# A change to a kernel

A Trainium2 kernel in Tile. Each change is traced through the code before it is run; then its result is given, and at the end why.

## The inputs

From the reference program:

~~~python
D_MODEL = 2048
BATCH = 1
SEQ = 512
DEPTH = 2
N_MIXERS = 2
GRID_W = 64
N_META = 16
NORM_EPS = 1e-6
ATTN_HEADS = 16
ATTN_KV_HEADS = 8
ATTN_GROUP = ATTN_HEADS // ATTN_KV_HEADS
ATTN_HEAD_DIM = 128
ATTN_WIDTH = ATTN_HEADS * ATTN_HEAD_DIM
ATTN_KV_WIDTH = ATTN_KV_HEADS * ATTN_HEAD_DIM
ATTN_IN = 2 * ATTN_WIDTH + 2 * ATTN_KV_WIDTH
Q_BLOCK = 128
ROPE_THETA = 10000.0
ROPE_AXIS_DIM = ATTN_HEAD_DIM // 2
GLA_HEADS = 4
GLA_KEY_DIM = D_MODEL // 2
GLA_VALUE_DIM = D_MODEL
GLA_HEAD_K = GLA_KEY_DIM // GLA_HEADS
GLA_HEAD_V = GLA_VALUE_DIM // GLA_HEADS
GLA_GATE_RANK = 16
GLA_GATE_NORMALIZER = 16.0
GLA_CHUNK = 64
GLA_IN = 2 * GLA_KEY_DIM + 2 * GLA_VALUE_DIM + 2 * GLA_GATE_RANK
N_ATTN_LAYERS = (DEPTH + 1) // 2
N_GLA_LAYERS = DEPTH // 2
kernel_name = "hybrid_attn_gla_interleaved_encoder"
_drawn_inputs = setup_inputs
def setup_inputs(seed: int = 0) -> dict:
    key = jax.random.key(seed)
    ks = jax.random.split(key, 13)
    f32 = jnp.float32
    nrm = lambda k, shape, scale: jax.random.normal(k, shape, f32) * scale
    return {
        "x": nrm(ks[0], (BATCH, SEQ, D_MODEL), 1.0),
        "meta_tokens": nrm(ks[1], (N_META, D_MODEL), 1.0),
        "pre_norm": 1.0 + nrm(ks[2], (DEPTH, D_MODEL), 0.02),
        "post_norm": 1.0 + nrm(ks[3], (DEPTH, D_MODEL), 0.02),
        "attn_w_in": nrm(ks[4], (N_ATTN_LAYERS, D_MODEL, ATTN_IN), D_MODEL ** -0.5),
        "attn_q_norm": 1.0 + nrm(ks[5], (N_ATTN_LAYERS, ATTN_HEAD_DIM), 0.02),
        "attn_k_norm": 1.0 + nrm(ks[6], (N_ATTN_LAYERS, ATTN_HEAD_DIM), 0.02),
        "attn_w_out": nrm(ks[7], (N_ATTN_LAYERS, ATTN_WIDTH, D_MODEL), ATTN_WIDTH ** -0.5),
        "gla_w_in": nrm(ks[8], (N_GLA_LAYERS, D_MODEL, GLA_IN), D_MODEL ** -0.5),
        "gla_gk_up": nrm(ks[9], (N_GLA_LAYERS, 2, GLA_GATE_RANK, GLA_KEY_DIM), GLA_GATE_RANK ** -0.5),
        "gla_gk_bias": nrm(ks[10], (N_GLA_LAYERS, 2, GLA_KEY_DIM), 0.1),
        "gla_o_norm": 1.0 + nrm(ks[11], (N_GLA_LAYERS, GLA_HEAD_V), 0.02),
        "gla_w_out": nrm(ks[12], (N_GLA_LAYERS, GLA_VALUE_DIM, D_MODEL), GLA_VALUE_DIM ** -0.5),
    }
def setup_inputs(seed=0):
    import zlib
    import numpy as np
    out = dict(_drawn_inputs(seed))
    spreads = {}
    factors = {'attn_k_norm': 2.782, 'gla_o_norm': 4.811}
    for name, (base, spread) in spreads.items():
        noise = np.random.default_rng([zlib.crc32(name.encode()), seed]).standard_normal(out[name].shape)
        drawn = base * np.exp(spread * noise) if base else spread * noise
        out[name] = __import__('jax').numpy.asarray(drawn.astype(out[name].dtype))
    for name, factor in factors.items():
        out[name] = (out[name] * factor).astype(out[name].dtype)
    return out
~~~

## The kernel

This version passes the check below. Parts that the changes do not touch are left out, as marked.

~~~python
import heapq
from itertools import chain
from contextlib import ExitStack
import concourse.bass as bass
import concourse.tile as tile
from concourse import bass_utils, mybir
from concourse.masks import make_identity
from concourse._compat import with_exitstack
F32 = mybir.dt.float32
F32R = mybir.dt.float32r
I32 = mybir.dt.int32
AF = mybir.ActivationFunctionType
ALU = mybir.AluOpType
AX = mybir.AxisListType
PSUM = bass.MemoryType.PSUM
DRAM = bass.MemoryType.DRAM
P = 128
D = 2048
KT = D // P
SEQ = 512
META = 16
T = SEQ + META
HALF = T // 2
EPS = 1e-6
HALVES = ((0, HALF), (HALF, T))
REAL = ((0, SEQ),)
HEADS = 16
KV = 8
G_HEADS = 4
SCALE = 128 ** -0.5
AHEAD = 400
SLOTS = (2.8, 3.5, 3.5, 3.5, 3.5, 3.5, 3.5, 2.6)
class Clock:
    def __init__(self):
        self.t, self.n, self.heap = 0.0, 0, []
    def after(self, dt, fn):
        self.n += 1
        heapq.heappush(self.heap, (self.t + dt, self.n, fn))
    def pop(self):
        t, _, fn = heapq.heappop(self.heap)
        self.t = max(self.t, t)
        fn()
    def step(self, cost):
        end = self.t + cost
        while self.heap and self.heap[0][0] <= end:
            self.pop()
        self.t = max(self.t, end)
    def drive(self, gen):
        h = {"done": False}
        def go():
            try:
                dt = next(gen)
            except StopIteration:
                h["done"] = True
                return
            self.after(dt, go)
        self.after(0.0, go)
        return h
    def finish(self, *hs):
        while not all(h["done"] for h in hs):
            self.pop()
    def flush(self):
        while self.heap:
            self.pop()
# ... lines 65 to 70 left out
):
    nc = tc.nc
    V, A, G, PE = nc.vector, nc.scalar, nc.gpsimd, nc.tensor
    clk = Clock()
    def pool(stack, name, bufs=1, **kw):
        return stack.enter_context(tc.tile_pool(name=name, bufs=bufs, reuse_waits="tile", **kw))
    const = pool(ctx, "const")
    scratch = pool(ctx, "scratch", space=DRAM)
    upool = pool(ctx, "upool")
    wpool = pool(ctx, "wpool", 3)
    ps_p = pool(ctx, "ps_p", 3, space=PSUM)
    h0_d = scratch.tile([KT, P, T], F32, name="h0_d")
    og_d = scratch.tile([KT, P, T], F32, name="og_d")
    h1_d = scratch.tile([4, P, D], F32, name="h1_d")
    with tc.high_priority():
        A.preload_act_table_set("natural_log_exp_and_others")
    ident = const.tile([P, P], F32, name="ident")
    make_identity(nc, ident)
    ones = const.tile([P, P], F32, name="ones")
    V.memset(ones, 1.0)
    ones_r = const.tile([P, P], F32R, name="ones_r")
    V.tensor_copy(ones_r, ones)
    rows = const.tile([P, P], F32, name="rows")
    rows0 = const.tile([KT, P], F32, name="rows0")
    G.memset(rows, 0.0)
    cols = const.tile([P, P], F32, name="cols")
    nc.sync.dma_start(out=rows0, in_=pre_norm[0].rearrange("(r p) -> r p", p=P))
    def col(i):
        return cols[:, i:i + 1]
    PRE, POST, BIAS, ONORM, QN, KN = 0, 32, 64, 80, 84, 85
    uh = upool.tile([P, KT, T], F32R, name="uh")
    ul = upool.tile([P, KT, T], F32R, name="ul")
    def split(hi, lo, src):
        A.copy(hi, src)
        V.tensor_tensor(lo, src, hi.bitcast(F32), op=ALU.subtract)
    def rsqrt_inplace(t):
        A.activation(t, t, AF.Ln)
        A.activation(t, t, AF.Exp, scale=-0.5)
    def sigmoid(o, g):
        A.activation(o, g, AF.Exp, scale=-1.0)
        A.activation(o, o, AF.Ln, bias=1.0)
        A.activation(o, o, AF.Exp, scale=-1.0)
    def weights(src, ahead=AHEAD, queue=nc.sync):
        n = src.shape[-1]
        with tc.high_priority(ahead):
            raw = wpool.tile([P, 1024], F32, tag="wraw", name="wraw", bufs=2)
            hi = wpool.tile([P, 1024], F32R, tag="whi", name="whi")
            lo = wpool.tile([P, 1024], F32R, tag="wlo", name="wlo")
            queue.dma_start(out=raw.rearrange("p (k n) -> p k n", n=n), in_=src)
            split(hi, lo, raw)
        return hi.rearrange("p (k n) -> p k n", n=n), lo.rearrange("p (k n) -> p k n", n=n)
    def three(ps, wh, wl, k, a, b, first, last):
        PE.matmul(ps, wh, uh[:, k, a:b], start=first, stop=False)
        PE.matmul(ps, wh, ul[:, k, a:b], start=False, stop=False)
        PE.matmul(ps, wl, uh[:, k, a:b], start=False, stop=last)
    def project(src, c0, parts, evac, last_k=None):
        ws = [weights(src[:, k0:k0 + 8, c0:c0 + P]) for k0 in (0, 8)]
        for a, b in parts:
            ps = ps_p.tile([P, 512], F32, tag="pp", name="pp")[:, :b - a]
            for k in range(KT):
                wh, wl = ws[k // 8]
                three(ps, wh[:, k % 8], wl[:, k % 8], k, a, b, k == 0, k == KT - 1)
                clk.step(3 * (b - a + 7) / 2400)
                if last_k and (a, b) == parts[-1]:
                    last_k(k)
            evac(ps, a, b)
    def group(srcs, accs, extra, ahead=AHEAD, halves=0, units=None):
        units = units or {}
        order = [(k, p) for p in (0, 1) for k in range(halves)] + [(k, None) for k in range(halves, KT)]
        for k, part in order:
            for i, (src, c0, n) in enumerate(srcs):
                nk = 1024 // n
                if k % nk == 0 and (i, k // nk) not in units:
                    units[i, k // nk] = weights(src[:, k:k + nk, c0:c0 + n], ahead)
            extra(k, part)
            for ps, i, off, a, b in accs:
                if part is not None and (a, b) != HALVES[part]:
                    continue
                wh, wl = units[i, k // (1024 // srcs[i][2])]
                kk = k % (1024 // srcs[i][2])
                three(ps, wh[:, kk, off:off + P], wl[:, kk, off:off + P], k, a, b, k == 0, k == KT - 1)
                clk.step(3 * (b - a + 7) / 2400)
    w_in0 = attn_w_in[0].rearrange("(k p) n -> p k n", p=P)
    w_out0 = attn_w_out[0].rearrange("(k p) n -> p k n", p=P)
    w_in1 = gla_w_in[0].rearrange("(k p) n -> p k n", p=P)
    w_out1 = gla_w_out[0].rearrange("(k p) n -> p k n", p=P)
    TOK = [(t, t * P, P if t < 4 else META) for t in range(5)]
    l0 = ExitStack()
    ps0 = ExitStack()
    c0 = pool(l0, "c0")
    cos = c0.tile([P, T], F32, name="cos")
    sin = c0.tile([P, T], F32, name="sin")
    rrow = c0.tile([P, T], F32, name="rrow")
    erow = c0.tile([P, T], F32, name="erow")
    rcol = c0.tile([P, 5], F32, name="rcol")
    wk = pool(l0, "wk0", 2)
    def take(wcol):
        qw = wk.tile([P, T], F32, tag="qw", name="qw")
        sq = wk.tile([P, T], F32, tag="sq", name="sq", bufs=1)
        def evac(ps, a, b):
            A.activation(qw[:, a:b], ps, AF.Copy, scale=wcol)
            A.activation(sq[:, a:b], ps, AF.Square)
        return qw, sq, evac
    def rope(qw, sq, outs, ps_t):
        qs = wk.tile([P, T], F32, tag="qs", name="qs", bufs=1)
# ... lines 176 to 178 left out
        sh = wk.tile([P, T], F32R, tag="sh", name="sh", bufs=1)
        sl = wk.tile([P, T], F32R, tag="sl", name="sl", bufs=1)
        split(sh, sl, sq)
        f = sq
        G.tensor_tensor(qw, qw, cos, op=ALU.mult)
        G.tensor_tensor(qs, qs, sin, op=ALU.mult)
        def late():
            for a, b in HALVES:
                ps = ps_t.tile([P, 512], F32, tag="t", name="ssq")[:, :b - a]
                PE.matmul(ps, ones_r, sh[:, a:b], start=True, stop=False)
                PE.matmul(ps, ones_r, sl[:, a:b], start=False, stop=True)
                V.scalar_tensor_tensor(f[:, a:b], ps, 1.0 / P, erow[:, a:b], op0=ALU.mult, op1=ALU.add)
            rsqrt_inplace(f)
            V.tensor_tensor(qw, qw, qs, op=ALU.add)
            V.tensor_tensor(qw, qw, f, op=ALU.mult)
            for hi, lo, a, b in outs:
                split(hi, lo, qw[:, a:b])
        clk.after(3.7, late)
    def qk_tiles():
        kh = wk.tile([P, T], F32R, tag="kh", name="kh")
        kl = wk.tile([P, T], F32R, tag="kl", name="kl")
        qh = wk.tile([P, 2 * T], F32R, tag="qh", name="qh")
        ql = wk.tile([P, 2 * T], F32R, tag="ql", name="ql")
        outs = ([(kh, kl, 0, T)], [(qh[:, :T], ql[:, :T], 0, T)],
                [(qh[:, Q1:], ql[:, Q1:], 0, SEQ), (qh[:, T:Q1], ql[:, T:Q1], SEQ, T)])
        return (qh, ql, kh, kl), outs
# ... lines 205 to 208 left out
    ps_g = pool(st, "ps_g", space=PSUM)
    ps_t = pool(st, "ps_t", 2, space=PSUM)
    xt = sp.tile([P, 4, D], F32, name="xt")
    xm = sp.tile([META, D], F32, name="xm")
    xs = [xt[:, t] for t in range(4)] + [xm]
    x_v = x[0].rearrange("(t p) d -> p t d", p=P)
    def load_x(c, n):
        nc.sync.dma_start(out=xt[:, :, c:c + n], in_=x_v[:, :, c:c + n])
# ... lines 217 to 219 left out
    for i, (si, off) in enumerate(((0, 0), (1, 0), (1, P))):
        for j, (a, b) in enumerate(HALVES):
            n = 2 * i + j
            if n < 3:
                ps = ps_p.tile([P, 512], F32, tag="pp", name="pp")
            else:
                ps = ps_g.tile([P, 512], F32, name=f"g{n}")
# ... lines 227 to 229 left out
    with tc.high_priority():
        ct = accs[-1][0]
        PE.transpose(ct[:, :KT], rows0, ident[:KT, :KT])
        pre0 = sp.tile([P, KT], F32, name="pre0")
# ... lines 234 to 236 left out
    for src, r0, n in vec:
        flat = src.rearrange("a b c -> (a b c)") if len(src.shape) == 3 else src.rearrange("a b -> (a b)")
        nc.gpsimd.dma_start(out=rows[r0:r0 + n, :], in_=flat.rearrange("(r p) -> r p", p=P))
    def meta():
        mt = ps_t.tile([P, 512], F32, tag="t", name="mt")[:, :KT * META].rearrange("p (k m) -> p k m", m=META)
        for k in range(KT):
            PE.transpose(mt[:, k], xm[:, k * P:(k + 1) * P], ident[:META, :META])
        h0m = sp.tile([P, KT, META], F32, name="h0m")
        V.tensor_copy(h0m, mt)
        nc.gpsimd.dma_start(out=h0_d[:, :, SEQ:].rearrange("k p m -> p k m"), in_=h0m)
        um = sp.tile([P, KT, META], F32, name="um")
        V.tensor_tensor(um, h0m, pre0.unsqueeze(2).broadcast_to([P, KT, META]), op=ALU.mult)
        split(uh[:, :, SEQ:], ul[:, :, SEQ:], um)
    ss = sp.tile([P, 5], F32, name="ss")
    ssq = sp.tile([P, 5, 4], F32, name="ssq")
    V.memset(ssq, 1.0)
    def start_k(k):
        pt = ps_t.tile([P, 512], F32, tag="t", name="pt")
# ... lines 255 to 259 left out
        h0 = s2.tile([P, SEQ], F32, tag="h0", name="h0", bufs=6)
# ... lines 261 to 266 left out
    def square(q, t):
        n, c = TOK[t][2], q * 512
        junk = s2.tile([P, 512], F32, tag="h0", name="junk", bufs=6)
        V.scalar_tensor_tensor(junk[:n], xs[t][:, c:c + 512], 1.0, xs[t][:, c:c + 512],
                               op0=ALU.mult, op1=ALU.mult, accum_out=ssq[:n, t, q:q + 1])
    accs.sort(key=lambda acc: acc[3])
    def start(k, _):
        for at, c, n in ((0, 256, 256), (0, 512, 512), (2, 1024, 512), (5, 1536, 512)):
            if at == k:
                load_x(c, n)
                if c == 256:
                    nc.sync.dma_start(out=xm, in_=meta_tokens)
        if k == 0:
            start_k(0)
            clk.after(0.9, meta)
        if k + 1 < KT:
            start_k(k + 1)
    group([(w_in0, 2048, P), (w_in0, 0, 256)], accs, start, 0, units=unit0)
    ct = ps_t.tile([P, 512], F32, tag="t", name="ct")
    PE.transpose(ct[:, :P], rows, ident)
    V.tensor_copy(cols, ct[:, :P])
    first, first_outs = qk_tiles()
    def taken(i):
        qw, sq, evac = take(col(QN if i else KN))
        for j, ps, a, b in banks:
            if j == i:
                evac(ps, a, b)
        return qw, sq
    head0 = taken(0)
    V.reduce_sum(ss, ssq, axis=AX.X)
# ... lines 297 to 299 left out
    for t, c, n in TOK:
        dg = s2.tile([P, P], F32, tag="dg", name="dg")
        V.tensor_scalar(dg, ident, ss[:, t:t + 1], None, op0=ALU.mult)
        mrow = ps_t.tile([P, 512], F32, tag="t", name="mrow")[:, :n]
        PE.matmul(mrow, ones, dg[:, :n], start=True, stop=True)
        V.tensor_copy(rrow[:, c:c + n], mrow)
    V.tensor_scalar(erow, rrow, EPS, None, op0=ALU.mult)
# ... lines 307 to 316 left out
    ps_t = pool(ps0, "ps_t0", 2, space=PSUM)
    ps_o = pool(ps0, "ps_o", space=PSUM)
    NP = 3
    REP = 80
    pn_bufs = [pb.tile([P, T + REP], F32, name=f"pn{i}") for i in range(NP)]
    for t in pn_bufs:
        G.memset(t, 0.0)
    vm_bufs = [pb.tile([REP, P], F32R, name=f"vm{i}") for i in range(2)]
# ... lines 325 to 327 left out
    def values(g):
        vh = wa.tile([P, 4, P], F32R, tag="vh", name="vh")
        vl = wa.tile([P, 4, P], F32R, tag="vl", name="vl")
        vm = vm_bufs[g % 2]
        vt = wa.tile([P, T], F32, tag="vt", name="vt", bufs=1)
        project(w_in0, 3072 + g * P, HALVES, lambda ps, a, b: A.copy(vt[:, a:b], ps))
        def late():
            ps = ps_t.tile([P, 512], F32, tag="t", name="vps")
# ... lines 336 to 342 left out
            pm = ps_t.tile([P, 512], F32, tag="t", name="vpm")[:META, :P]
# ... lines 344 to 351 left out
    def qkv(g):
        qk, outs = qk_tiles()
        for i, c in enumerate((2048 + g * P, 2 * g * P, (2 * g + 1) * P)):
            qw, sq, evac = take(col(KN if i == 0 else QN))
            project(w_in0, c, HALVES, evac)
            rope(qw, sq, outs[i], ps_t)
        return qk, values(g)
    def gate(h, last_k=None):
        gr = wa.tile([P, T], F32, tag="gr", name="gr", bufs=1)
        project(w_in0, 4096 + h * P, HALVES,
                lambda ps, a, b: V.tensor_tensor(gr[:, a:b], ps, rrow[:, a:b], op=ALU.mult), last_k)
        gs = wa.tile([P, T], F32, tag="gs", name="gs", bufs=2)
        sigmoid(gs, gr)
        G.tensor_tensor(gs, gs, gr, op=ALU.mult)
        return gs
    def softmax(n, qh, ql, kh, kl):
        s = ps_s.tile([P, 2, 512], F32, tag="s", name="s")[:n, :, :HALF]
# ... lines 369 to 372 left out
        mx = wa.tile([P, 1], F32, tag="mx", name="mx")[:n]
        sm = wa.tile([P, 1], F32, tag="sm", name="sm")[:n]
        V.reduce_max(mx, s, axis=AX.XY)
# ... lines 376 to 384 left out
    def transposed(pn, n, puts):
        pt = ps_t.tile([P, 512], F32, tag="t", name="pT").rearrange("p (t q) -> p t q", t=4)
        for t in range(4):
            PE.transpose(pt[:, t, :n], pn[:, t * P:(t + 1) * P], ident[:n, :n])
        pm = ps_t.tile([P, 512], F32, tag="t", name="pTm")[:REP]
        PE.transpose(pm[:, :n], pn[:, T:], ident[:n, :n])
        for (ph, pl, pmt), qc, c, m in puts:
            A.copy(ph[:, :, c:c + m], pt[:, :, qc:qc + m])
            V.tensor_tensor(pl[:, :, c:c + m], pt[:, :, qc:qc + m], ph[:, :, c:c + m].bitcast(F32), op=ALU.subtract)
            A.copy(pmt[:, c:c + m], pm[:, qc:qc + m])
            V.tensor_tensor(pmt[64:, c:c + m], pm[64:, qc:qc + m], pmt[64:, c:c + m].bitcast(F32), op=ALU.subtract)
    def p_tiles():
        ph = wa.tile([P, 4, 272], F32R, tag="ph", name="ph")
        pl = wa.tile([P, 4, 272], F32R, tag="pl", name="pl")
        pmt = wa.tile([REP, 272], F32R, tag="pmt", name="pmt")
        return ph, pl, pmt
    def weighted(pts, c, n, vv, o_sb):
        ph, pl, pmt = pts
        vh, vl, vm = vv
        o = ps_o.tile([P, 512], F32, tag="o", name="o")[:, :n]
        for t in range(4):
            PE.matmul(o, vh[:, t, :], ph[:, t, :n], start=(t == 0), stop=False)
            PE.matmul(o, vh[:, t, :], pl[:, t, :n], start=False, stop=False)
            PE.matmul(o, vl[:, t, :], ph[:, t, :n], start=False, stop=False)
        PE.matmul(o, vm, pmt[:, :n], start=False, stop=True)
        A.copy(o_sb[:, c:c + n], o)
# ... lines 411 to 440 left out
    def o_tiles():
        return [wa.tile([P, T], F32, tag="o", name="o_sb", bufs=4) for _ in range(2)]
# ... lines 443 to 446 left out
        att = clk.drive(attention(qk, vv, o_sb, SLOTS[g]))
# ... lines 448 to 459 left out
    last_gs = [gate(14)]
    slots = [wk.tile([P, T], F32, tag=tag, name="ogr", **kw) for tag, kw in
             (("qw", {}), ("qw", {}), ("qs", dict(bufs=1)), ("sq", dict(bufs=1)))]
    slots.append(wa.tile([P, T], F32, tag="vt", name="ogr", bufs=1))
    NS = len(slots)
    def load_og(k):
        if k < 14:
            nc.sync.dma_start(out=slots[k % NS], in_=og_d[k])
    def reload(k):
        if k < 14:
            og = slots[k % NS]
        else:
            if k == 14:
                clk.finish(att)
            og = o_sb[k - 14]
            V.tensor_tensor(og, og, last_gs[k - 14], op=ALU.mult)
        split(uh[:, k], ul[:, k], og)
        load_og(k + NS)
    for k in range(NS):
        load_og(k)
    EARLY = 4
    last_gs.append(gate(15, lambda k: reload(k - 10) if 10 <= k < 10 + EARLY else None))
    accs0, banks0 = [], []
    for m in range(2):
        for j, (a, b) in enumerate(HALVES):
            ps = (ps_t.tile([P, 512], F32, tag="t", name="po") if m and j else
                  ps_p.tile([P, 512], F32, tag="pp", name="pp"))[:, :b - a]
            accs0.append((ps, 0, m * P, a, b))
            banks0.append((m, ps, a, b))
    group([(w_out0, 0, 256)], accs0, lambda k, _: reload(k) if k >= EARLY else None)
    l0.close()
    c1 = pool(ctx, "c1")
    r1row = c1.tile([P, T], F32, name="r1row")
    r1col = c1.tile([P, 5], F32, name="r1col")
    lrs = [c1.tile([80, T], F32R, name=f"lr{d}") for d in range(2)]
    ups = c1.tile([80, 2, 1024], F32R, name="ups")
    kf = c1.tile([P, 2, T], F32, name="kf")
    qf = c1.tile([P, 2, SEQ], F32, name="qf")
    tr = ExitStack()
    tp = pool(tr, "tp")
    t2 = pool(tr, "t2", 2)
    hs = [tp.tile([P, T], F32, name=f"h{k}") for k in range(KT)]
    acc = tp.tile([P, T], F32, name="acc")
    r0 = tp.tile([P, T], F32, name="r0")
    wr = tp.tile([P, KT, 32], F32, name="wr")
    nc.gpsimd.dma_start(out=wr, in_=w_in1[:, :, 6144:6176])
    wl = tp.tile([P, KT, P], F32R, name="wl")
    G.memset(wl.bitcast(F32), 0.0)
    for d in range(2):
        split(wl[:, :, d * 32:d * 32 + 16], wl[:, :, 64 + d * 32:80 + d * 32], wr[:, :, d * 16:d * 16 + 16])
    ur = tp.tile([16, 2, 1024], F32, name="ur")
# ... lines 511 to 516 left out
    fold = tp.tile([P, 64], F32, name="fold")
    for r in (0, 64):
        V.tensor_copy(fold[r:r + 64], ident[r:r + 64, r:r + 64])
    def squares(m, ps, a, b):
        A.activation(hs[m][:, a:b], ps, AF.Copy, scale=col(POST + m))
        if m == 0:
            A.activation(acc[:, a:b], ps, AF.Square)
            return
        sq = t2.tile([P, 512], F32, tag="sq", name="sq")[:, :b - a]
        A.activation(sq, ps, AF.Square)
        if m < KT - 1:
            G.tensor_tensor(acc[:, a:b], acc[:, a:b], sq, op=ALU.add)
        return sq
    for m, ps, a, b in banks0:
        squares(m, ps, a, b)
    ps0.close()
    ps_g = pool(tr, "ps_g1", space=PSUM)
    ps_t = pool(tr, "ps_t1", space=PSUM)
    def mean_rsqrt(row, parts, a, b):
        ps = ps_t.tile([P, 512], F32, tag="t", name="ssq")[:, :b - a]
        for i, p in enumerate(parts):
            PE.matmul(ps, ones, p, start=(i == 0), stop=(i == len(parts) - 1))
        V.tensor_scalar(row[:, a:b], ps, 1.0 / D, EPS, op0=ALU.mult, op1=ALU.add)
        rsqrt_inplace(row[:, a:b])
    def residual(k, a, b):
        if a == 0:
            h0s[k] = t2.tile([P, T], F32, tag="h0", name="h0", bufs=6)
            nc.sync.dma_start(out=h0s[k], in_=h0_d[k])
        h, hi = hs[k][:, a:b], uh[:, k, a:b]
        V.tensor_tensor(h, h, r0[:, a:b], op=ALU.mult)
        (G if k % 2 else V).tensor_tensor(h, h, h0s[k][:, a:b], op=ALU.add)
        A.activation(hi, h, AF.Copy, scale=col(PRE + KT + k))
        V.scalar_tensor_tensor(ul[:, k, a:b], h, col(PRE + KT + k), hi.bitcast(F32), op0=ALU.mult, op1=ALU.subtract)
        if k == 0:
            A.activation(acc[:, a:b], h, AF.Square)
        else:
            sq = t2.tile([P, T], F32, tag="sq1", name="sq1")[:, :b - a]
            A.activation(sq, h, AF.Square)
            G.tensor_tensor(acc[:, a:b], acc[:, a:b], sq, op=ALU.add)
    accs1, banks1 = [], []
    for i in range(2):
        for a, b in HALVES:
            ps = ps_g.tile([P, 512], F32, name=f"g{i}{a}")[:, :b - a]
            accs1.append((ps, 0, i * P, a, b))
            banks1.append((i, ps, a, b))
    plr = [(ps_p.tile([P, 512], F32, tag="pp", name="plr")[:, :b - a], a, b) for a, b in HALVES]
    def low_rank(k, part):
        ahead(1)
        for ps, a, b in plr[slice(None) if part is None else slice(part, part + 1)]:
# ... lines 566 to 569 left out
        ps = (ps_p.tile([P, 512], F32, tag="pp", name="ht") if k % 2 else
              ps_t.tile([P, 512], F32, tag="t", name="ht"))
        for t in range(4):
            PE.transpose(ps[:, t * P:(t + 1) * P], hs[k][:, t * P:(t + 1) * P], ident)
        hb = t2.tile([P, 512], F32, tag="hb", name="hb")
        A.copy(hb, ps)
        nc.sync.dma_start(out=h1_d[:, :, k * P:(k + 1) * P].rearrange("t p c -> p t c"),
                            in_=hb.rearrange("p (t c) -> p t c", t=4))
    def evac(ps, a, b):
        sq = squares(m, ps, a, b)
        if m == KT - 1:
            if a == 0:
                clk.after(1.5, lambda: mean_rsqrt(r0, [acc[:, a:b], sq], a, b))
                clk.after(2.5, lambda: ahead(NA))
            else:
                clk.after(0.9, lambda: mean_rsqrt(r0, [acc[:, a:b], sq], a, b))
    NA, NB = 2, 6
    h0s = {}
    tasks = [(k, a, b) for a, b in HALVES for k in range(NB)] + [(k, 0, T) for k in range(NB, KT)]
    def ahead(n):
        for _ in range(n):
            if tasks:
                residual(*tasks.pop(0))
    for m in range(2, KT):
        project(w_out0, m * P, HALVES, evac)
    group([(w_in1, 1024, 256)], accs1, low_rank, halves=NB)
    for a, b in HALVES:
        mean_rsqrt(r1row, [acc[:, a:b]], a, b)
    def take_k(i, ps, a, b):
        V.tensor_tensor(kf[:, i, a:b], ps, r1row[:, a:b], op=ALU.mult)
    def take_q(i, ps, a, b):
        V.scalar_tensor_tensor(qf[:, i, a:b], ps, 1.0 / 16, r1row[:, a:b], op0=ALU.mult, op1=ALU.mult)
    lt = tp.tile([P, T], F32, name="lt")
    for ps, a, b in plr:
        V.tensor_tensor(lt[:, a:b], ps, r1row[:, a:b], op=ALU.mult)
    for i, ps, a, b in banks1:
        take_k(i, ps, a, b)
    project(w_in1, 0, REAL, lambda ps, a, b: take_q(0, ps, a, b))
    for a, b in HALVES:
        ps = ps_t.tile([P, 512], F32, tag="t", name="lrf")[:64, :b - a]
# ... lines 610 to 615 left out
    for t, c, n in TOK:
        ps = ps_t.tile([P, 512], F32, tag="t", name="rt")[:n, :P]
# ... lines 618 to 624 left out
    g2 = pool(l1, "g2", 2)
# ... lines 626 to 628 left out
    mask_f = cg.tile([P, P], F32, name="mask_f")
    mask_b = cg.tile([P, P], F32, name="mask_b")
    G.affine_select(out=mask_f, in_=ones, pattern=[[1, P]], compare_op=ALU.is_ge, fill=0.0, base=0, channel_multiplier=-1)
    G.affine_select(out=mask_b, in_=ones, pattern=[[-1, P]], compare_op=ALU.is_gt, fill=0.0, base=0, channel_multiplier=1)
    am = [cg.tile([80, 256], F32R, name=f"am{i}") for i in range(2)]
    vm = cg.tile([80, 512], F32R, name="vm")
    for t in am + [vm]:
        G.memset(t.bitcast(F32), 0.0)
    bf = c2.tile([P, 2, T], F32, name="bf")
    bb = c2.tile([P, 2, SEQ], F32, name="bb")
    cf = cg.tile([P, 2, 5, 2], F32, name="cf")
    cb = cg.tile([P, 2, 4, 2], F32, name="cb")
    vh = cg.tile([P, 4, 512], F32R, name="vh")
    vl = cg.tile([P, 4, 512], F32R, name="vl")
    gs = cg.tile([P, 4, SEQ], F32, name="gs")
    ah = [cg.tile([P, 4, 256], F32R, name=f"ah{i}") for i in range(2)]
    al = [cg.tile([P, 4, 256], F32R, name=f"al{i}") for i in range(2)]
    V.memset(bb[:, :, 0:1], 0.0)
    MID = 64
    def gates(h):
        one = ones[:, 0:1].broadcast_to([P, SEQ])
        for d in range(2):
            parts = HALVES if d == 0 else REAL
            n = T if d == 0 else SEQ
            for i in range(2):
                z = g2.tile([P, T], F32, tag="z", name="z", bufs=1)[:, :n]
                e = g2.tile([P, T], F32, tag="e", name="e", bufs=1)[:, :n]
                for a, b in parts:
                    ps = ps_m.tile([P, 512], F32, tag="m", name="pz")[:, :b - a]
# ... lines 658 to 677 left out
    def decayed(src, b, cc, j, sgn, c, n, what):
        full = {"q": 256, "k": P, "km": META}[what]
        e = g2.tile([P, 2, full], F32, tag=f"e{what}", name=f"e{what}")[:, :, :n]
# ... lines 681 to 687 left out
        hi = g2.tile([P, 2, full], F32R, tag=f"h{what}", name=f"h{what}")[:, :, :n]
        lo = g2.tile([P, 2, full], F32R, tag=f"l{what}", name=f"l{what}")[:, :, :n]
        split(hi, lo, e)
        return hi, lo
    def matmuls(ps, kk, qq):
        for i in range(2):
            PE.matmul(ps, kk[0][:, i], qq[0][:, i], start=(i == 0), stop=False)
            PE.matmul(ps, kk[0][:, i], qq[1][:, i], start=False, stop=False)
            PE.matmul(ps, kk[1][:, i], qq[0][:, i], start=False, stop=(i == 1))
    def scores(slot):
# ... lines 698 to 709 left out
        for item in todo + [None]:
# ... lines 711 to 719 left out
            if prev is not None:
                (half_, d_, j_, c_, n_, last_), (kk, qq) = prev
                if d_ == "m":
                    ps = ps_s.tile([P, 512], F32, tag="s", name="sm")[:META, :256]
# ... lines 724 to 727 left out
                else:
                    ps = ps_s.tile([P, 512], F32, tag="s", name="ss")[:, c_ - 256 * half_:c_ - 256 * half_ + n_]
                    matmuls(ps, kk, qq)
                    pend[d_] = ps
                    if last_:
                        f, b = pend.pop("f", None), pend.pop("b", None)
                        src = f if b is None else b
                        if f is not None and b is not None:
                            at = g2.tile([P, 256], F32, tag="at", name="at", bufs=1)
# ... lines 737 to 746 left out
    def outputs(h, slot):
        for half in range(2):
            i0 = half * 256
            ogs = [g2.tile([P, 2, 256], F32, tag="eq", name="og") for _ in range(2)]
            acc = g2.tile([P, 512], F32, tag="acc", name="acc", bufs=1)
            for d2 in range(2):
                o = ps_o.tile([P, 2, 256], F32, tag="o", name="o")
# ... lines 754 to 765 left out
                else:
                    sq = g2.tile([P, T], F32, tag="e", name="sq", bufs=1)[:, :512]
# ... lines 768 to 772 left out
            ps = ps_m.tile([P, 512], F32, tag="m", name="sso")[:, :256]
            yield 1.0
            PE.matmul(ps, ones, acc[:, :256], start=True, stop=True)
            r = g2.tile([P, 256], F32, tag="r", name="r", bufs=1)
# ... lines 777 to 786 left out
    def value_tile(h, i):
        vt = g2.tile([P, T], F32, tag="vt", name="vt", bufs=1)
        project(w_in1, 2048 + h * 512 + i * P, HALVES, lambda ps, a, b: A.copy(vt[:, a:b], ps))
        dv = slice(i * P, (i + 1) * P)
        def late():
            ps = ps_m.tile([P, 512], F32, tag="m", name="vps")
            for t in range(4):
                PE.transpose(ps[:, t * P:(t + 1) * P], vt[:, t * P:(t + 1) * P], ident)
            for t in range(4):
                pst = ps[:, t * P:(t + 1) * P]
                A.activation(vh[:, t, dv], pst, AF.Copy, scale=r1col[:, t:t + 1])
                V.scalar_tensor_tensor(vl[:, t, dv], pst, r1col[:, t:t + 1], vh[:, t, dv].bitcast(F32),
                                       op0=ALU.mult, op1=ALU.subtract)
        def later():
            pm = ps_m.tile([P, 512], F32, tag="m", name="vpm")[:META, :P]
            PE.transpose(pm, vt[:, SEQ:T], ident)
            rm = r1col[:META, 4:5]
            A.activation(vm[0:META, dv], pm, AF.Copy, scale=rm)
            A.activation(vm[64:64 + META, dv], pm, AF.Copy, scale=rm)
            V.scalar_tensor_tensor(vm[32:32 + META, dv], pm, rm, vm[0:META, dv].bitcast(F32),
                                   op0=ALU.mult, op1=ALU.subtract)
        clk.after(1.4, late)
        clk.after(6, later)
    def gate_tile(h, i, last_k=None):
        gr = g2.tile([P, SEQ], F32, tag="gr", name="gr", bufs=1)
        project(w_in1, 4096 + h * 512 + i * P, REAL,
                lambda ps, a, b: V.tensor_tensor(gr, ps, r1row[:, a:b], op=ALU.mult), last_k)
        sigmoid(gs[:, i], gr)
        V.scalar_tensor_tensor(gs[:, i], gs[:, i], col(ONORM + i), gr, op0=ALU.mult, op1=ALU.mult)
    EARLY1 = 5
    wp = [bf[:, 0, :SEQ], bf[:, 1, :SEQ], bb[:, 0], bb[:, 1]]
    def load_og1(k):
        if k < 12:
            nc.sync.dma_start(out=slots1[k % len(slots1)], in_=og_d[k][:, :SEQ])
    def reload1(k):
        split(uh[:, k, :SEQ], ul[:, k, :SEQ], slots1[k % len(slots1)])
        load_og1(k + len(slots1))
    for h in range(G_HEADS):
# ... lines 825 to 837 left out
        for i in range(4):
            if h == G_HEADS - 1 and i == 3:
                clk.finish(sc)
                slots1 = [kf[:, 0, :SEQ], kf[:, 1, :SEQ], qf[:, 0], qf[:, 1]]
                slots1.append(g2.tile([P, T], F32, tag="z", name="ogr", bufs=1)[:, :SEQ])
                slots1.append(g2.tile([P, T], F32, tag="vt", name="ogr", bufs=1)[:, :SEQ])
# ... lines 844 to 853 left out
    pv = clk.drive(outputs(G_HEADS - 1, 3.6))
    def token_group(n, banks, on_k=None, evac=None):
        ns = slice(n * 512, (n + 1) * 512)
        units = {}
# ... lines 858 to 872 left out
    banks = [ps_p.tile([P, 512], F32, tag="pp", name="pp") for _ in range(3)]
    banks.append(ps_s.tile([P, 512], F32, tag="s", name="pf"))
# ... lines 875 to 878 left out
    h1 = [fp.tile([P, D], F32, name=f"h1_{t}") for t in range(4)]
    y = [fp.tile([P, D], F32, name=f"y{t}") for t in range(4)]
    for t in range(4):
        nc.gpsimd.dma_start(out=h1[t], in_=h1_d[t])
    ss = fp.tile([P, 4, 4], F32, name="ss")
    rt = fp.tile([P, 4], F32, name="rt")
    def take_y(n, t, ps):
        ns = slice(n * 512, (n + 1) * 512)
        junk = f2.tile([P, 512], F32, tag="junk", name="junk")
        A.activation(junk, ps, AF.Square, accum_out=ss[:, t, n:n + 1])
        if n == 3:
            V.reduce_sum(rt[:, t:t + 1], ss[:, t], axis=AX.X)
            V.tensor_scalar(rt[:, t:t + 1], rt[:, t:t + 1], 1.0 / D, EPS, op0=ALU.mult, op1=ALU.add)
        V.tensor_tensor(y[t][:, ns], ps, wp[n], op=ALU.mult)
    def finish_token(t, ps):
        take_y(3, t, ps)
        r = rt[:, t:t + 1]
        rsqrt_inplace(r)
        for n in range(4):
            ns = slice(n * 512, (n + 1) * 512)
            V.scalar_tensor_tensor(y[t][:, ns], y[t][:, ns], r, h1[t][:, ns], op0=ALU.mult, op1=ALU.add)
            nc.sync.dma_start(out=out[0, t * P:(t + 1) * P, ns], in_=y[t][:, ns])
    for t, ps in enumerate(banks):
        take_y(0, t, ps)
    s_, o_, m_, p_ = (ps_s, "s"), (ps_o, "o"), (ps_m, "m"), (ps_p, "pp")
    for n, own in ((1, (s_, o_, o_, m_)), (2, (p_, p_, p_, s_)), (3, (s_, o_, o_, m_))):
        banks = [p.tile([P, 512], F32, tag=tag, name="f") for p, tag in own]
        token_group(n, banks, evac=finish_token if n == 3 else None)
# ... lines 907 to 910 left out
_INS = ['x', 'meta_tokens', 'pre_norm', 'post_norm', 'attn_w_in', 'attn_q_norm', 'attn_k_norm', 'attn_w_out',
        'gla_w_in', 'gla_gk_up', 'gla_gk_bias', 'gla_o_norm', 'gla_w_out']
_OUTS = [((1, SEQ, D), 'float32')]
def _rope_tables():
    import numpy as np
    pos = np.arange(SEQ)
    inv = np.float32(10000.0) ** (-np.arange(0, 64, 2, dtype=np.float32) / np.float32(64))
    ang = np.zeros((P, T), np.float32)
    d = np.arange(P)
    axis = np.where((d < 64)[:, None], (pos // 64)[None, :], (pos % 64)[None, :]).astype(np.float32)
    ang[:, :SEQ] = axis * inv[d % 32][:, None]
    sign = np.where(d % 64 < 32, -1.0, 1.0).astype(np.float32)[:, None]
    return np.cos(ang).astype(np.float32), (np.sin(ang) * sign).astype(np.float32)
def kernel(**inputs):
# ... lines 925 to 933 left out
    for name, a in given:
        arrays[f"in_{name}_dram"] = a
        args.append(nc.dram_tensor(f"in_{name}_dram", a.shape, _mybir.dt.from_np(a.dtype), kind="ExternalInput").ap())
    for i, (shape, dtype) in enumerate(_OUTS):
        dt = _mybir.dt.from_np(_np.dtype(dtype))
        args.append(nc.dram_tensor(f"out_{i}_dram", shape, dt, kind="ExternalOutput").ap())
# ... lines 940 to 944 left out
~~~

## The check

Each version is built for the chip and then run in the instruction-level simulator with its race detector on. The run must end, and the outputs must be finite and agree with the reference within bounds. A version can fail by a data race, a semaphore race, a deadlock, NaN or inf, wrong values, a read of memory that it has not written, or a refusal by the build. The simulator fills memory that was never written with NaN and refuses most reads of bytes that still belong to an earlier tile. Tile gives a tile its slot at its first write; tiles of one tag take their slots in the order in which the code first writes them, while other ready work may be reordered; a deadlock over slots is found when the kernel is built.

## Change 1, to the kernel above

~~~diff
--- before.py
+++ after.py
@@ -29,6 +29,7 @@
 G_HEADS = 4
 SCALE = 128 ** -0.5
 AHEAD = 400
+RAWS = 6
 SLOTS = (2.8, 3.5, 3.5, 3.5, 3.5, 3.5, 3.5, 2.6)
 class Clock:
     def __init__(self):
@@ -150,6 +151,63 @@
                 kk = k % (1024 // srcs[i][2])
                 three(ps, wh[:, kk, off:off + P], wl[:, kk, off:off + P], k, a, b, k == 0, k == KT - 1)
                 clk.step(3 * (b - a + 7) / 2400)
+    def split_neg(hi, lo, src):
+        A.activation(hi, src, AF.Copy, scale=-1.0)
+        V.scalar_tensor_tensor(lo, src, -1.0, hi.bitcast(F32), op0=ALU.mult, op1=ALU.subtract)
+    def split_w(raw, ahead=AHEAD):
+        with tc.high_priority(ahead):
+            hi = wpool.tile([P, 1024], F32R, tag="whi", name="whi")
+            lo = wpool.tile([P, 1024], F32R, tag="wlo", name="wlo")
+            split(hi, lo, raw)
+        return hi.rearrange("p (k n) -> p k n", n=P), lo.rearrange("p (k n) -> p k n", n=P)
+    class Pair:
+        def __init__(self, src, c0, rawp, ahead=2 * AHEAD):
+            self.src, self.c0, self.rawp, self.ahead, self.raw = src, c0, rawp, ahead, {}
+        def block(self, i, j):
+            if (i, j) not in self.raw:
+                with tc.high_priority(self.ahead):
+                    t = (wpool.tile([P, 1024], F32, tag="wraw", name="wraw", bufs=2) if j else
+                         self.rawp.tile([P, 1024], F32, tag="sraw", name="sraw", bufs=RAWS))
+                    c = self.c0 + i * P
+                    nc.sync.dma_start(out=t.rearrange("p (k n) -> p k n", n=P), in_=self.src[:, 8 * j:8 * j + 8, c:c + P])
+                self.raw[i, j] = t
+            return self.raw[i, j]
+        def sums(self):
+            a11, a21, a22 = self.block(0, 0), self.block(1, 0), self.block(1, 1)
+            with tc.high_priority(self.ahead):
+                self.s1 = self.rawp.tile([P, 1024], F32, tag="sraw", name="s1", bufs=RAWS)
+                G.tensor_tensor(self.s1, a21, a22, op=ALU.add)
+                G.tensor_tensor(a21, a11, a21, op=ALU.add)
+            self.block(0, 1)
+        def weights(self, n):
+            if n == 1:
+                return split_w(self.block(0, 0))
+            if n == 6:
+                a11 = self.block(0, 0)
+                with tc.high_priority(self.ahead):
+                    G.tensor_tensor(a11, a11, self.s1, op=ALU.add)
+                return split_w(a11)
+            if n == 2:
+                return split_w(self.block(0, 1))
+            if n == 7:
+                return split_w(self.block(1, 0))
+            if n == 5:
+                return split_w(self.s1)
+            if n == 4:
+                return split_w(self.block(1, 1))
+            a12 = self.block(0, 1)
+            with tc.high_priority(self.ahead):
+                G.tensor_tensor(a12, a12, self.block(0, 0), op=ALU.add)
+            return split_w(a12)
+    def product(w, u):
+        (wh, wl), (bh, bl) = w, u
+        ps = ps_p.tile([P, 512], F32, tag="pp", name="pp")[:, :HALF]
+        for k in range(8):
+            PE.matmul(ps, wh[:, k], bh[:, k], start=(k == 0), stop=False)
+            PE.matmul(ps, wh[:, k], bl[:, k], start=False, stop=False)
+            PE.matmul(ps, wl[:, k], bh[:, k], start=False, stop=(k == 7))
+            clk.step(3 * (HALF + 14) / 2400)
+        return ps
     w_in0 = attn_w_in[0].rearrange("(k p) n -> p k n", p=P)
     w_out0 = attn_w_out[0].rearrange("(k p) n -> p k n", p=P)
     w_in1 = gla_w_in[0].rearrange("(k p) n -> p k n", p=P)
@@ -461,46 +519,174 @@
     slots = [wk.tile([P, T], F32, tag=tag, name="ogr", **kw) for tag, kw in
              (("qw", {}), ("qw", {}), ("qs", dict(bufs=1)), ("sq", dict(bufs=1)))]
     slots.append(wa.tile([P, T], F32, tag="vt", name="ogr", bufs=1))
+    slots = [t[:, a:b] for t in slots for a, b in HALVES]
     NS = len(slots)
-    def load_og(k):
+    def load_a(k):
         if k < 14:
-            nc.sync.dma_start(out=slots[k % NS], in_=og_d[k])
-    def reload(k):
+            nc.sync.dma_start(out=slots[k % NS], in_=og_d[k][:, :HALF])
+    def reload_a(k):
         if k < 14:
             og = slots[k % NS]
         else:
-            if k == 14:
-                clk.finish(att)
             og = o_sb[k - 14]
             V.tensor_tensor(og, og, last_gs[k - 14], op=ALU.mult)
-        split(uh[:, k], ul[:, k], og)
-        load_og(k + NS)
+            nc.gpsimd.dma_start(out=og_d[k], in_=og)
+            og = og[:, :HALF]
+        split(uh[:, k, :HALF], ul[:, k, :HALF], og)
+        load_a(k + NS)
     for k in range(NS):
-        load_og(k)
-    EARLY = 4
-    last_gs.append(gate(15, lambda k: reload(k - 10) if 10 <= k < 10 + EARLY else None))
-    accs0, banks0 = [], []
-    for m in range(2):
-        for j, (a, b) in enumerate(HALVES):
-            ps = (ps_t.tile([P, 512], F32, tag="t", name="po") if m and j else
-                  ps_p.tile([P, 512], F32, tag="pp", name="pp"))[:, :b - a]
-            accs0.append((ps, 0, m * P, a, b))
-            banks0.append((m, ps, a, b))
-    group([(w_out0, 0, 256)], accs0, lambda k, _: reload(k) if k >= EARLY else None)
+        load_a(k)
+    last_gs.append(gate(15, lambda k: reload_a(k - 2) if 2 <= k < 10 else None))
+    NX = 4
+    def half_weights(m, j):
+        return weights(w_out0[:, 8 * j:8 * j + 8, m * P:(m + 1) * P])
+    B11, B21 = [(uh[:, k:k + 8, :HALF], ul[:, k:k + 8, :HALF]) for k in (0, 8)]
+    B22, T1 = [(uh[:, k:k + 8, HALF:], ul[:, k:k + 8, HALF:]) for k in (8, 0)]
+    early = []
+    for i in range(3):
+        early.append(product(half_weights(2 * i, 0), B11))
+        for k in (8 + 2 * i, 9 + 2 * i):
+            reload_a(k)
+    clk.finish(att)
+    reload_a(14)
+    reload_a(15)
+    clk.flush()
     l0.close()
+    ps0.close()
+    tr = ExitStack()
+    ps_g = pool(tr, "ps_g1", 4, space=PSUM)
+    ps_t = pool(tr, "ps_t1", space=PSUM)
+    arp = pool(ctx, "ar", side="right")
+    acc = arp.tile([P, T], F32, name="acc")
+    r0 = arp.tile([P, T], F32, name="r0")
+    so = ExitStack()
+    sop = pool(so, "sop", side="right")
+    so2 = pool(so, "so2", 2, side="right")
+    T2, T3, T4 = [tuple(sop.tile([P, 8, HALF], F32R, name=f"t{i}{w}") for w in "hl") for i in (2, 3, 4)]
+    y_d = scratch.tile([KT, P, T], F32, name="y_d")
+    def sums_of(j):
+        o1 = so2.tile([P, T], F32, tag="og", name="o1")
+        o2 = so2.tile([P, T], F32, tag="og", name="o2")
+        nc.sync.dma_start(out=o1, in_=og_d[j])
+        nc.sync.dma_start(out=o2, in_=og_d[j + 8])
+        (b11, b12), (b21, b22) = [[o[:, a:b] for a, b in HALVES] for o in (o1, o2)]
+        d1, d2, d3, d4 = [so2.tile([P, HALF], F32, tag=f"d{i}", name=f"d{i}", bufs=1) for i in range(4)]
+        G.tensor_tensor(d1, b12, b11, op=ALU.subtract)
+        G.tensor_tensor(d2, d1, b22, op=ALU.subtract)
+        G.tensor_tensor(d3, b22, b12, op=ALU.subtract)
+        G.tensor_tensor(d4, d2, b21, op=ALU.add)
+        split(B22[0][:, j], B22[1][:, j], b22)
+        split_neg(T1[0][:, j], T1[1][:, j], d1)
+        split(T2[0][:, j], T2[1][:, j], d2)
+        split(T3[0][:, j], T3[1][:, j], d3)
+        split_neg(T4[0][:, j], T4[1][:, j], d4)
+    p1s, ys = {}, {}
+    def piece():
+        return so2.tile([P, HALF], F32, tag="y", name="y", bufs=NX + 6)
+    def take_p1(i, ps):
+        p1s[i] = so2.tile([P, HALF], F32, tag="p1", name="p1", bufs=NX)
+        A.copy(p1s[i], ps)
+    def take_c11(i, ps):
+        ys[2 * i, 0] = piece()
+        V.tensor_tensor(ys[2 * i, 0], ps, p1s[i], op=ALU.add)
+    for i in range(3):
+        take_p1(i, early[i])
+    for i in range(3, NX):
+        take_p1(i, product(half_weights(2 * i, 0), B11))
+        sums_of(i - 3)
+    for i in range(NX):
+        take_c11(i, product(half_weights(2 * i, 1), B21))
+        sums_of(i + NX - 3)
+        if i == 2:
+            sums_of(7)
+    def done(m, j, first=False, last=None):
+        a, b = HALVES[j]
+        y = ys.pop((m, j))
+        if first:
+            A.activation(acc[:, a:b], y, AF.Square)
+        elif last is None:
+            sq = so2.tile([P, HALF], F32, tag="sq", name="sq", bufs=2)
+            A.activation(sq, y, AF.Square)
+            G.tensor_tensor(acc[:, a:b], acc[:, a:b], sq, op=ALU.add)
+        else:
+            sq = so2.tile([P, HALF], F32, tag=f"d{m % 2 + 2 * j}", name="sql", bufs=1)
+            A.activation(sq, y, AF.Square)
+            last.append(sq)
+        nc.gpsimd.dma_start(out=y_d[m][:, a:b], in_=y)
+    def mean_rsqrt(row, parts, a, b):
+        ps = ps_t.tile([P, 512], F32, tag="t", name="ssq")[:, :b - a]
+        for i, p in enumerate(parts):
+            PE.matmul(ps, ones, p, start=(i == 0), stop=(i == len(parts) - 1))
+        V.tensor_scalar(row[:, a:b], ps, 1.0 / D, EPS, op0=ALU.mult, op1=ALU.add)
+        rsqrt_inplace(row[:, a:b])
+    def residual(k, a, b):
+        if a == 0:
+            hs[k] = t2.tile([P, T], F32, tag="hk", name="hk", bufs=10)
+            nc.sync.dma_start(out=hs[k], in_=y_d[k])
+            h0s[k] = t2.tile([P, T], F32, tag="h0", name="h0", bufs=6)
+            nc.sync.dma_start(out=h0s[k], in_=h0_d[k])
+        h, hi = hs[k][:, a:b], uh[:, k, a:b]
+        V.scalar_tensor_tensor(h, h, col(POST + k), r0[:, a:b], op0=ALU.mult, op1=ALU.mult)
+        (G if k % 2 else V).tensor_tensor(h, h, h0s[k][:, a:b], op=ALU.add)
+        A.activation(hi, h, AF.Copy, scale=col(PRE + KT + k))
+        V.scalar_tensor_tensor(ul[:, k, a:b], h, col(PRE + KT + k), hi.bitcast(F32), op0=ALU.mult, op1=ALU.subtract)
+        if k == 0:
+            A.activation(acc[:, a:b], h, AF.Square)
+        else:
+            sq = t2.tile([P, T], F32, tag="sq1", name="sq1")[:, :b - a]
+            A.activation(sq, h, AF.Square)
+            G.tensor_tensor(acc[:, a:b], acc[:, a:b], sq, op=ALU.add)
+    def pair_products(i, last):
+        pr = Pair(w_out0, 2 * i * P, so2)
+        pr.sums()
+        if i >= NX:
+            take_p1(i, product(pr.weights(1), B11))
+        u2, u3, u4 = [so2.tile([P, HALF], F32, tag=f"u{n}", name=f"u{n}", bufs=1) for n in (2, 3, 4)]
+        V.tensor_tensor(u2, product(pr.weights(6), T2), p1s[i], op=ALU.add)
+        if i >= NX:
+            take_c11(i, product(pr.weights(2), B21))
+        V.tensor_tensor(u3, product(pr.weights(7), T3), u2, op=ALU.add)
+        ps = product(pr.weights(4), T4)
+        y = ys[2 * i + 1, 0] = piece()
+        V.scalar_tensor_tensor(y, ps, -1.0, u3, op0=ALU.mult, op1=ALU.subtract)
+        sa = [] if last else None
+        done(2 * i, 0, i == 0, sa)
+        done(2 * i + 1, 0, False, sa)
+        if last:
+            clk.after(1.2, lambda: mean_rsqrt(r0, [acc[:, :HALF], *sa], 0, HALF))
+        ps = product(pr.weights(5), T1)
+        y = ys[2 * i + 1, 1] = piece()
+        V.scalar_tensor_tensor(y, ps, -1.0, u3, op0=ALU.mult, op1=ALU.subtract)
+        V.tensor_tensor(u4, ps, u2, op=ALU.add)
+        sb = [] if last else None
+        done(2 * i + 1, 1, i == 0, sb)
+        ps = product(pr.weights(3), B22)
+        y = ys[2 * i, 1] = piece()
+        V.tensor_tensor(y, ps, u4, op=ALU.add)
+        done(2 * i, 1, False, sb)
+        if last:
+            mean_rsqrt(r0, [acc[:, HALF:], *sb], HALF, T)
+    NA, NB = 2, 6
+    hs, h0s = {}, {}
+    tasks = [(k, a, b) for a, b in HALVES for k in range(NB)] + [(k, 0, T) for k in range(NB, KT)]
+    def ahead(n):
+        for _ in range(n):
+            if tasks:
+                residual(*tasks.pop(0))
+    for i in range(8):
+        pair_products(i, i == 7)
+    clk.flush()
+    so.close()
     c1 = pool(ctx, "c1")
-    r1row = c1.tile([P, T], F32, name="r1row")
+    r1row = r0
     r1col = c1.tile([P, 5], F32, name="r1col")
     lrs = [c1.tile([80, T], F32R, name=f"lr{d}") for d in range(2)]
     ups = c1.tile([80, 2, 1024], F32R, name="ups")
     kf = c1.tile([P, 2, T], F32, name="kf")
     qf = c1.tile([P, 2, SEQ], F32, name="qf")
-    tr = ExitStack()
+    t2 = pool(tr, "t2", 2)
     tp = pool(tr, "tp")
-    t2 = pool(tr, "t2", 2)
-    hs = [tp.tile([P, T], F32, name=f"h{k}") for k in range(KT)]
-    acc = tp.tile([P, T], F32, name="acc")
-    r0 = tp.tile([P, T], F32, name="r0")
+    ahead(NA)
     wr = tp.tile([P, KT, 32], F32, name="wr")
     nc.gpsimd.dma_start(out=wr, in_=w_in1[:, :, 6144:6176])
     wl = tp.tile([P, KT, P], F32R, name="wl")
@@ -517,46 +703,10 @@
     fold = tp.tile([P, 64], F32, name="fold")
     for r in (0, 64):
         V.tensor_copy(fold[r:r + 64], ident[r:r + 64, r:r + 64])
-    def squares(m, ps, a, b):
-        A.activation(hs[m][:, a:b], ps, AF.Copy, scale=col(POST + m))
-        if m == 0:
-            A.activation(acc[:, a:b], ps, AF.Square)
-            return
-        sq = t2.tile([P, 512], F32, tag="sq", name="sq")[:, :b - a]
-        A.activation(sq, ps, AF.Square)
-        if m < KT - 1:
-            G.tensor_tensor(acc[:, a:b], acc[:, a:b], sq, op=ALU.add)
-        return sq
-    for m, ps, a, b in banks0:
-        squares(m, ps, a, b)
-    ps0.close()
-    ps_g = pool(tr, "ps_g1", space=PSUM)
-    ps_t = pool(tr, "ps_t1", space=PSUM)
-    def mean_rsqrt(row, parts, a, b):
-        ps = ps_t.tile([P, 512], F32, tag="t", name="ssq")[:, :b - a]
-        for i, p in enumerate(parts):
-            PE.matmul(ps, ones, p, start=(i == 0), stop=(i == len(parts) - 1))
-        V.tensor_scalar(row[:, a:b], ps, 1.0 / D, EPS, op0=ALU.mult, op1=ALU.add)
-        rsqrt_inplace(row[:, a:b])
-    def residual(k, a, b):
-        if a == 0:
-            h0s[k] = t2.tile([P, T], F32, tag="h0", name="h0", bufs=6)
-            nc.sync.dma_start(out=h0s[k], in_=h0_d[k])
-        h, hi = hs[k][:, a:b], uh[:, k, a:b]
-        V.tensor_tensor(h, h, r0[:, a:b], op=ALU.mult)
-        (G if k % 2 else V).tensor_tensor(h, h, h0s[k][:, a:b], op=ALU.add)
-        A.activation(hi, h, AF.Copy, scale=col(PRE + KT + k))
-        V.scalar_tensor_tensor(ul[:, k, a:b], h, col(PRE + KT + k), hi.bitcast(F32), op0=ALU.mult, op1=ALU.subtract)
-        if k == 0:
-            A.activation(acc[:, a:b], h, AF.Square)
-        else:
-            sq = t2.tile([P, T], F32, tag="sq1", name="sq1")[:, :b - a]
-            A.activation(sq, h, AF.Square)
-            G.tensor_tensor(acc[:, a:b], acc[:, a:b], sq, op=ALU.add)
     accs1, banks1 = [], []
     for i in range(2):
         for a, b in HALVES:
-            ps = ps_g.tile([P, 512], F32, name=f"g{i}{a}")[:, :b - a]
+            ps = ps_g.tile([P, 512], F32, tag="g", name="g")[:, :b - a]
             accs1.append((ps, 0, i * P, a, b))
             banks1.append((i, ps, a, b))
     plr = [(ps_p.tile([P, 512], F32, tag="pp", name="plr")[:, :b - a], a, b) for a, b in HALVES]
@@ -575,23 +725,6 @@
         A.copy(hb, ps)
         nc.sync.dma_start(out=h1_d[:, :, k * P:(k + 1) * P].rearrange("t p c -> p t c"),
                             in_=hb.rearrange("p (t c) -> p t c", t=4))
-    def evac(ps, a, b):
-        sq = squares(m, ps, a, b)
-        if m == KT - 1:
-            if a == 0:
-                clk.after(1.5, lambda: mean_rsqrt(r0, [acc[:, a:b], sq], a, b))
-                clk.after(2.5, lambda: ahead(NA))
-            else:
-                clk.after(0.9, lambda: mean_rsqrt(r0, [acc[:, a:b], sq], a, b))
-    NA, NB = 2, 6
-    h0s = {}
-    tasks = [(k, a, b) for a, b in HALVES for k in range(NB)] + [(k, 0, T) for k in range(NB, KT)]
-    def ahead(n):
-        for _ in range(n):
-            if tasks:
-                residual(*tasks.pop(0))
-    for m in range(2, KT):
-        project(w_out0, m * P, HALVES, evac)
     group([(w_in1, 1024, 256)], accs1, low_rank, halves=NB)
     for a, b in HALVES:
         mean_rsqrt(r1row, [acc[:, a:b]], a, b)
@@ -808,7 +941,7 @@
         clk.after(1.4, late)
         clk.after(6, later)
     def gate_tile(h, i, last_k=None):
-        gr = g2.tile([P, SEQ], F32, tag="gr", name="gr", bufs=1)
+        gr = acc[:, :SEQ]
         project(w_in1, 4096 + h * 512 + i * P, REAL,
                 lambda ps, a, b: V.tensor_tensor(gr, ps, r1row[:, a:b], op=ALU.mult), last_k)
         sigmoid(gs[:, i], gr)
~~~

### Trace

1. The hunks in order.
 - Header: `RAWS = 6`.
 - Helpers: `split_neg`, `split_w`, class `Pair` (tags `wraw` bufs 2, `sraw` bufs 6, `whi`/`wlo` bufs 3) and `product` (tag `pp`, 3 PSUM banks, 24 matmuls over k = 0..7).
 - Layer 0 output: `slots` becomes ten half-width views. `reload_a` fills only `uh[:, k, :HALF]`. `NX = 4`. Three `early` products run before `l0.close()`.
 - New right-side pools `ar`, `sop`, `so2`. Tiles T2, T3, T4 are `[P, 8, HALF]` as hi/lo. New are `y_d`, `sums_of`, `pair_products` and `residual` reading `y_d`; `r1row = r0`.
 - Old `squares`, `evac` and the `project(w_out0, ...)` loop are removed. `ps_g` gets tag `g`, bufs 4. `gr` becomes `acc[:, :SEQ]`.

2. Does `reload_a` overwrite `uh` while gate 15 reads it? `last_k` fires only for `(a, b) == parts[-1]`, the second half. By then all 16 k of columns 0..263 have been issued. k = 2 calls `reload_a(0)` and k = 9 calls `reload_a(7)`, each writing only `[:HALF]`. The second-half matmuls read `[HALF:]`, so the byte ranges are disjoint, and Tile orders the earlier first-half reads before these writes.

3. Half slots: NS = 10, and loads 0..9 come first. `reload_a(0)` then issues `load_a(10)` into slot 0, and `reload_a(3)` issues `load_a(13)`; later ones do nothing. `reload_a(8..13)` run in the three `early` trips. 14 and 15 follow `clk.finish(att)`, multiply by `last_gs[0]` and `last_gs[1]`, and store all of `og_d[k]`. So `og_d` is complete for `sums_of`, closed by `nc.gpsimd.dma_start(out=og_d[k], in_=og)`.

4. PSUM: the three `early` tiles occupy the three `pp` banks. The next `pp` request is the product for i = 3, after `take_p1(i, early[i])` for i = 0..2, so those releases precede it. Whether attention itself draws on `ps_p` lies in left-out lines. After `ps0.close()` the banks are 3 + 4 + 1 = 8, which fits.

5. Algebra. From the code: s1 = A21+A22, a21 becomes A11+A21, a11 becomes A11+A21+A22, and a12 becomes that plus A12. On the other side T1 = B11−B12, T2 = B12−B11−B22, T3 = B22−B12, T4 = B11+B22−B12−B21.
 This is the Winograd scheme with the second row of A negated. C11 = P1+P2 and C12 = P3+P5+u2. C21 = −P4−u3 is `V.scalar_tensor_tensor(y, ps, -1.0, u3, op0=ALU.mult, op1=ALU.subtract)`, and C22 has the same form. `weights(1)` is taken before `weights(6)` alters a11, and `s1` reads a21 before a21 is overwritten. The signs agree.

6. Who writes the eight k slices that `product` reads from T2, T3, T4 and T1/B22? Only `sums_of(j)`, one j per call: `split(T2[0][:, j], T2[1][:, j], d2)` and its siblings. The calls with NX = 4:
 - `for i in range(3, NX)`: only i = 3, giving `sums_of(0)`.
 - `for i in range(NX)`: `sums_of(i + NX - 3)`, with i = 0, 1, 2, 3 giving j = 1, 2, 3, 4.
 - `if i == 2: sums_of(7)` adds j = 7.
 The set is {0, 1, 2, 3, 4, 7}. Slices j = 5 and j = 6 have no call.

7. Could another line fill j = 5 and 6? `sums_of` appears nowhere else in the changed region, and T2, T3, T4 are touched otherwise only as operands of `product`. No memset covers `sop`. The left-out lines of this hunk's neighbourhood lie before T2 exists or after `so.close()`. As a check on the intent, NX = 5 would give 0, 1, then 2..6, plus 7: all eight. The constant and the index arithmetic disagree at 4.

8. First reader: `pair_products(0)` runs `product(pr.weights(6), T2)`. Its loop `for k in range(8)` reaches `PE.matmul(ps, wh[:, k], bh[:, k], ...)` at k = 5, with `bh` = T2 hi. These 264 columns × 4 bytes on 128 partitions were never written under that tile. T2 has its slot from the j = 0 write, so the tile exists but bytes 5·1056..7·1056 of each partition are either untouched (NaN) or remain of an earlier tile, since `l0` and earlier pools used SBUF there or nearby. Either way it is a read of unwritten or foreign bytes. T1 and B22 at j = 5 and 6 would instead hold stale gate inputs in `uh[:, 5, HALF:]` and the like, giving wrong values, but later.

9. Could something stop the run earlier? SBUF while `so2` is open, in bytes: const 6·512 = 3072; `uh`+`ul` 67584; `wpool` 8192+12288+12288 = 32768; `ar` 4224; `sop` 6·8448 = 50688; `so2` og 4224, d 4224, y 10560, p1 4224, sq 2112, sraw 24576, u 3168 = 53088. The sum is 211424. The Trainium skill's SBUF page gives about 208 KiB usable, so about 1,400 bytes stay free on the printed tiles. Left-out const tiles could change this, but nothing printed exceeds it.

10. Slot cycles. `wraw` holds a22 and a12 of one pair, both consumed before the next pair's blocks. `sraw` needs 3 per pair out of 6. `p1` has 4 live at most: p1 of pair 4 follows the last use of p1 of pair 0. `y`: four C11 pieces plus three per pair, with 10 slots. Under strict rotation the first piece of pair 3 would take C11(3)'s slot, but `done(6, 0)` does not depend on that piece, so it can run. The `sql` tiles use d0, d1, d3, d2, all distinct. No cycle shows.

11. Remaining places. `hk` with bufs 10: hs[10] is first written after hs[0] is no longer needed by the second-half pass, as far as the printed lines show. `acc` is started by `done(0, 0, True)` and `done(1, 1, True)`, each ahead of its half's additions. `gr = acc[:, :SEQ]` follows `mean_rsqrt(r1row, [acc[:, a:b]], a, b)`. These close.

12. Weighing: the missing `sums_of(5)` and `sums_of(6)` are certain on every schedule, and the first matmuls over T2 at k = 5 meet them. Stale `uh` slices come after that, and the thin space margin is only possible. The forecast is a read of never-written data, which would appear as NaN if the simulator let it pass.

Verdict before the run: it reads memory that it has not written, or goes out of bounds (chance of passing: 3 in 100).

### Result

The version read memory that it had not written, or went out of bounds.

~~~text
RuntimeError: Attempt to read data for sbuf tensor t2h_9647 (id: 840) accessed memory that's potentially conflicting with
  - vl_7123 (line 388, id: 642)
~~~

## Trying a fix

Step 6 found this fault: `t2h_9647` is the hi tile of T2, whose slices 5 and 6 have no `sums_of` call. `vl_7123` is the earlier layer 0 tile still owning bytes there, the foreign-bytes branch of step 8. Both slices need their call before `pair_products(0)`.

~~~diff
--- before.py
+++ after.py
@@ -598,6 +598,6 @@
         take_c11(i, product(half_weights(2 * i, 1), B21))
         sums_of(i + NX - 3)
-        if i == 2:
-            sums_of(7)
+        if i:
+            sums_of(i + 4)
     def done(m, j, first=False, last=None):
         a, b = HALVES[j]
~~~

`sums_of(i + NX - 3)` still gives 1 to 4, the earlier loop gives 0, and trips 1 to 3 now add 5, 6 and 7: all eight, once each. No buffer grows, whereas `NX = 5` would add 2112 bytes against the about 1,400 that step 9 leaves. The two extra calls reuse `og` and `d0` to `d3` in program order. A later fault in the products, in `residual` or in left-out lines could still show. Chance of passing: 83 in 100.

The patched version passed the check.

The pass confirms that, with `sums_of(5)` and `sums_of(6)` called, the check finds no fault in the later products or `residual`; the patched version was not run on a chip. The patch cures the fault and gives up no part of the change; slice 7 only moves from trip 2 to trip 3. No other place needs mending at `NX = 4`, but the literal in `sums_of(i + 4)` fits that value alone.

## Why change 1 failed

The deciding rule comes from the check: a tile's first write gives it its slot, but bytes that the tile has not yet written may still belong to an earlier tile, and most reads of them are refused, as here. Before the change no tiles of sums were needed: the `w_out0` matmuls read `uh` and `ul`, and `reload` filled every k slice of them.

A chip would be harmed too (not run): the products would sum leftover bytes in place of the missing terms, with stale inputs in T1 and B22 as well.

The trace in hindsight. Step 6 decided it by running both loops by hand. Its set {0, 1, 2, 3, 4, 7} recounts exactly, as does step 7's remark that 5 would have covered all eight. Step 8 named the right reader, tile and slices.

A statement in step 10 is false: "four C11 pieces plus three per pair". For pairs 4 to 7, `take_c11` inside `pair_products` adds a fourth piece, so those pairs take four. The finding does not rest on it.

The result settles step 8's choice between untouched bytes and an earlier tile's bytes: an earlier tile's. Step 12 forecast never-written data that would appear as NaN, and there the message differs: it names bytes of an earlier tile. It also settles step 9's doubt, since the kernel was built and reached the simulator. Steps 4, 9 and 11 set aside left-out lines. The same two added calls fill the stale T1 and B22 slices that step 8 named, and the patched version passed.

To carry over. When a change spreads the filling of a buffer over loops whose bounds depend on a constant, list every index the calls produce at the constant's actual value and compare that set with the range the reader loops over.
